# A change to a kernel

A Trainium2 kernel in raw Bass. Each change is traced through the code before it is run; then its result is given, and at the end why.

## The inputs

From the reference program:

~~~python
D_MODEL = 1024
BATCH = 1
SEQ = 256
DEPTH = 1
DEC_BATCH = 8
DEC_SEQ = 1
PAST_LEN = 2048
PAGE_SIZE = 128
POOL_WIDTH = 1024
POOL_WINDOWS = (2, 4, 8, 16)
POOL_GROUPS = len(POOL_WINDOWS)
POOL_GROUP_WIDTH = POOL_WIDTH // POOL_GROUPS
POOL_BUF = max(POOL_WINDOWS) - 1
RET_HEADS = 4
RET_QK_DIM = D_MODEL // RET_HEADS
RET_V_DIM = 2 * D_MODEL // RET_HEADS
RET_QK_WIDTH = RET_HEADS * RET_QK_DIM
RET_V_WIDTH = RET_HEADS * RET_V_DIM
RET_CHUNK = 128
ROPE_BASE = 10000.0
IN_SIZES = (POOL_WIDTH, RET_QK_WIDTH, RET_QK_WIDTH, RET_V_WIDTH, RET_V_WIDTH, D_MODEL, D_MODEL)
IN_WIDTH = sum(IN_SIZES)
IN_SPLITS = tuple(int(s) for s in np.cumsum(IN_SIZES)[:-1])
N_EXPERTS = 32
TOP_K = 4
D_EXPERT = D_MODEL
SWIGLU_LIMIT = 7.0
SWIGLU_ALPHA = 1.702
N_MOD = 6
EPS = 1e-6
kernel_name = "pool_retention_moe_adaln_decode_step"
_drawn_inputs = setup_inputs
def setup_inputs(seed: int = 0) -> dict:
    key = jax.random.key(seed)
    ks = jax.random.split(key, 24)
    f32 = jnp.float32
    D, E, F = D_MODEL, N_EXPERTS, D_EXPERT
    def nrm(k, shape, scale):
        return jax.random.normal(k, shape, f32) * scale
    return {
        "x_prompt": nrm(ks[0], (BATCH, SEQ, D), 1.0),
        "x_sample": nrm(ks[1], (DEC_BATCH, DEC_SEQ, D), 1.0),
        "c_prompt": nrm(ks[2], (BATCH, D), 1.0),
        "c_sample": nrm(ks[3], (DEC_BATCH, D), 1.0),
        "state_pool": nrm(ks[4], (DEPTH, DEC_BATCH, POOL_BUF, POOL_WIDTH), 1.0),
        "state_ret": nrm(ks[5], (DEPTH, DEC_BATCH, RET_HEADS, RET_QK_DIM, RET_V_DIM), 1.0),
        "w_ada": nrm(ks[6], (DEPTH, D, N_MOD * D), 0.5 * D ** -0.5),
        "b_ada": nrm(ks[7], (DEPTH, N_MOD * D), 0.02),
        "norm1_g": 1.0 + nrm(ks[8], (DEPTH, D), 0.1),
        "w_in": nrm(ks[9], (DEPTH, D, IN_WIDTH), D ** -0.5),
        "w_pool": nrm(ks[10], (DEPTH, POOL_GROUPS, POOL_GROUP_WIDTH, POOL_GROUP_WIDTH), POOL_GROUP_WIDTH ** -0.5),
        "pool_scale": 1.0 + nrm(ks[11], (DEPTH, POOL_WIDTH), 0.1),
        "w_up_pool": nrm(ks[12], (DEPTH, POOL_WIDTH, D), POOL_WIDTH ** -0.5),
        "w_up_ret": nrm(ks[13], (DEPTH, RET_V_WIDTH, D), RET_V_WIDTH ** -0.5),
        "w_out": nrm(ks[14], (DEPTH, D, D), D ** -0.5),
        "norm2_g": 1.0 + nrm(ks[15], (DEPTH, D), 0.1),
        "w_router": nrm(ks[16], (DEPTH, D, E), D ** -0.5),
        "b_router": nrm(ks[17], (DEPTH, E), 0.01),
        "w_expert_in": nrm(ks[18], (DEPTH, E, D, 2 * F), D ** -0.5),
        "b_expert_in": nrm(ks[19], (DEPTH, E, 2 * F), 0.01),
        "w_expert_out": nrm(ks[20], (DEPTH, E, F, D), F ** -0.5),
        "b_expert_out": nrm(ks[21], (DEPTH, E, D), 0.01),
        "final_norm_g": 1.0 + nrm(ks[22], (D,), 0.1),
    }
def setup_inputs(seed=0):
    import zlib
    import numpy as np
    out = dict(_drawn_inputs(seed))
    spreads = {}
    factors = {'pool_scale': 2.763, 'b_router': 7.716, 'b_expert_in': 29.991, 'b_expert_out': 36.611}
    for name, (base, spread) in spreads.items():
        noise = np.random.default_rng([zlib.crc32(name.encode()), seed]).standard_normal(out[name].shape)
        drawn = base * np.exp(spread * noise) if base else spread * noise
        out[name] = __import__('jax').numpy.asarray(drawn.astype(out[name].dtype))
    for name, factor in factors.items():
        out[name] = (out[name] * factor).astype(out[name].dtype)
    return out
~~~

## The kernel

This version passes the check below. Parts that the changes do not touch are left out, as marked.

~~~python
from contextlib import ExitStack
import numpy as np
import concourse.bass as bass
from concourse import mybir
F32 = mybir.dt.float32
F32R = mybir.dt.float32r
BF16 = mybir.dt.bfloat16
U32 = mybir.dt.uint32
I32 = mybir.dt.int32
ALU = mybir.AluOpType
ACT = mybir.ActivationFunctionType
AX = mybir.AxisListType.X
P = 128
D = 1024
KC = D // P
TP, TS = 256, 8
T = TP + TS
NB = 1 + TS
COL = 512
HEADS, QK, VD = 4, 256, 512
# ... lines 21 to 24 left out
BUF = 15
E = 32
TOPK = 4
LIMIT, ALPHA, EPS = 7.0, 1.702, 1e-6
PAST = 2048
GROUP = 32
ADA_CHUNKS = 12
ADA_FIRST = 4
ADA_TURNED = (7, 4, 7)
IN_BLOCKS = IN_W // COL
IN_ORDER = (0, 1, 4, 5, 2, 3, 6, 7, 8, 9, 10, 11, 12, 13, 14, 15, 16, 17)
PLAIN = 10
STATE_AT = [(11, 2), (11, 3)] + [(p, j) for p in range(12, 16) for j in range(3)] + [(16, 0), (16, 1)]
HEADS_AT = {(9, 3): (0,), (10, 1): (1, 2), (10, 2): (3,), (10, 3): (4,), (11, 0): (5, 6), (11, 1): (7,)}
SCORES_AT = {(9, 2): 0, (9, 3): 1, (10, 2): 2, (10, 3): 3}
SPOTS = 4
EARLY_STATES = 6
V_TURNED = (4, 7, 5, 6)
RING = 3
PAD = 16
EXT = PAD + TP
POOL_GW = D // len(WINDOWS)
SKIP = 4096.0
SLOTS = 32
SIDES = P // SLOTS
QUARTER = D // SIDES
OVERS = 8
ITEMS = E + T * TOPK // SLOTS
# ... lines 53 to 59 stand in the diff
GAMMA = [float(np.exp(np.log(np.float32(1) - np.float32(2) ** np.float32(-5 - h)))) for h in range(HEADS)]
TILES = [(0, P), (P, P), (TP, TS)]
CONST = {}
_at = 0
for _name, _w in [("ident", P), ("iota", P), ("selc", T), ("iota3", 3 * E), ("slotval", 3), ("over", 8), ("eye96", 36),
                  ("ones", P), ("upper", P), ("align", 1), ("cos", T), ("sin", T), ("decay", HEADS * TP), ("kdecay", 2 * HEADS),
                  ("sel", TS * P), ("eye8", TS * TS), ("cntinv", 4 * TP),
                  ("slot", P), ("skip", 1)]:
    CONST[_name] = (_at, _w)
    _at += _w
CONST_W = _at
EARLY_W = CONST["ones"][0] + P
def constant_table():
    t = np.zeros((P, CONST_W), np.float32)
    def put(name, a):
        a = np.asarray(a, np.float32).reshape(a.shape[0], -1)
        t[:a.shape[0], CONST[name][0]:CONST[name][0] + a.shape[1]] = a
    pos = np.concatenate([np.arange(TP), np.full(TS, PAST)]).astype(np.float32)
    inv = np.power(np.float32(10000.0), -np.arange(P, dtype=np.float32) / np.float32(P)).astype(np.float32)
    ang = (inv[:, None] * pos[None, :]).astype(np.float32)
    put("cos", np.cos(ang))
    put("sin", np.sin(ang))
    lg = np.log(1.0 - 2.0 ** (-5.0 - np.arange(HEADS)))
    j, i = np.arange(P)[:, None], np.arange(TP)[None, :]
    put("decay", np.stack([np.where(i >= j, np.exp(g * np.maximum(i - j, 0)), 0.0) for g in lg], 1))
    put("kdecay", np.stack([np.exp(g * (TP - 1 - (np.arange(P) + P * a))) for a in range(2) for g in lg], 1))
    put("ident", np.eye(P))
    put("upper", np.triu(np.ones((P, P)), 1))
# ... lines 88 to 101 left out
def trunk_kernel(nc, x_prompt, x_sample, c_prompt, c_sample, state_pool, state_ret, w_ada, b_ada, norm1_g, w_in,
# ... lines 103 to 105 left out
    moe_rows = nc.dram_tensor("moe_rows", (T, D), F32, kind="Internal").ap()
    kept_rows = nc.dram_tensor("kept_rows", (2, NB, D), F32, kind="Internal").ap()
    ctx = ExitStack()
    with ctx:
        top = [(nc.sbuf_base + 63) // 64 * 64]
        def at(name, shape, offset, dt=F32):
            return nc.alloc_sbuf_tensor_at(name, shape, dt, offset=offset)
# ... lines 113 to 118 left out
        dead_at = top[0] + 4 * CONST["ones"][0]
        ct = new("ct", [P, CONST_W])
        xT = new("xT", [P, KC, T])
# ... lines 122 to 183 left out
        xg = new("xg", [P, QUARTER])
        xgT = new("xgT", [P, 2, SIDES * SLOTS])
# ... lines 186 to 199 left out
        rows_at = top[0] = v_at
# ... lines 201 to 214 left out
        gate_side = new("gate_side", [P, QUARTER])
        last_i = new("last_i", [P, 1], I32)
        gate_sample = new("gate_sample", [SIDES * TS, QUARTER])
        out_rows = new("out_rows", [P, QUARTER])
        gated = new("gated", [P, QUARTER])
        slot_rows = new("slot_rows", [P, TP])
        slot_samples = new("slot_samples", [P, SIDES * TS])
        sample_sum = new("sample_sum", [SIDES * TS, QUARTER])
        slot_f = new("slot_f", [P, 1])
        zero_h = new("zero_h", [P, COL], BF16)
# ... lines 225 to 227 left out
        sample_rows = new("sample_rows", [SIDES * TS, QUARTER])
# ... lines 229 to 236 left out
        picked = new("picked", [P, 3, P])
        bias_sel = new("bias_sel", [96, SLOTS], BF16)
        slot_v = new("slot_v", [P, 3, E, 2])
        rankm = new("rankm", [P, 3, E])
        slot_u = new("slot_u", [P, 1], U32)
        slots_u = new("slots_u", [P, ITEMS + 1], U32)
        slots_w = new("slots_w", [P, ITEMS + 1])
        logits = new("logits", [P, 3, E])
        top8 = new("top8", [P, 3, 8])
        idx8 = new("idx8", [P, 3, 8], U32)
        idxf = new("idxf", [P, 3, 8])
        wk = new("wk", [P, 3, TOPK])
        wsum = new("wsum", [P, 3])
        rstd3 = new("rstd3", [P, 3])
        small = new("small", [P, 16])
        maskt = new("maskt", [P, 3, E])
        bias_out = new("bias_out", [96, SLOTS], BF16)
        upper_h = new("upper_h", [P, P], BF16)
        ones_h = new("ones_h", [P, P], BF16)
        mask_h = new("mask_h", [P, 3, E], BF16)
        sh_q = new("sh_q", [P, QUARTER])
        assert top[0] <= nc.sbuf_usable_end, (top[0], nc.sbuf_usable_end)
        ct_at = dead_at - 4 * CONST["ones"][0]
        kdec_late = at("kdec_late", [P, 2, QK], ct_at + 4 * CONST["cos"][0])
        v_late = at("v_late", [P, 2, VD], ct_at + 4 * CONST["cntinv"][0])
        late_stage = at("late_stage", [P, 2, VD], late_at)
        b_full = at("b_full", [96, 2 * D], v_at + 16384)
        b_full_out = at("b_full_out", [96, D], work + (G0 + 16) * T * 4)
# ... lines 265 to 271 stand in the diff
            a, w = CONST[name]
            return ct[0:rows, a:a + w]
        ident = const("ident")
        ones = const("ones")
        def over(ap, n):
            return ap.unsqueeze(1).broadcast_to([ap.shape[0], n, ap.shape[1]])
# ... lines 278 to 286 stand in the diff
        samples_ready = sem("samples_ready")
        gate_taken = sem("gate_taken")
        split_prepared, values_split = sem("split_prepared"), sem("values_split")
        mix_in, v_loaded = sem("mix_in"), sem("v_loaded")
        st_loaded, st_stored = [sem(f"st_loaded{i}") for i in range(SPOTS)], [sem(f"st_stored{i}") for i in range(SPOTS)]
        loaded = [sem(f"loaded{s}") for s in range(RING)]
        vec_turned, vec_copied = sem("vec_turned"), sem("vec_copied")
        x_turned, x_copied = sem("x_turned"), sem("x_copied")
        c_silu, c_turned, c_copied = sem("c_silu"), sem("c_turned"), sem("c_copied")
        pool_turned, pool_copied = sem("pool_turned"), sem("pool_copied")
        sq_ready, sq_summed = sem("sq_ready"), sem("sq_summed")
        var_ready, std_ready = sem("var_ready"), sem("std_ready")
        ada_ready, ada_staged, ada_turned, mod_ready = sem("ada_ready"), sem("ada_staged"), sem("ada_turned"), sem("mod_ready")
        normed, h_ready = sem("normed"), sem("h_ready")
        in_ready = sem("in_ready")
        even_taken, odd_taken = sem("even_taken"), sem("odd_taken")
        pool_step, pool_done = sem("pool_step"), sem("pool_done")
        tail_turned, tail_copied, tail_stored = sem("tail_turned"), sem("tail_copied"), sem("tail_stored")
        v_turned, v_copied = sem("v_turned"), sem("v_copied")
        rotated, mask_ready = sem("rotated"), sem("mask_ready")
        k_turned, k_copied = sem("k_turned"), sem("k_copied")
        scored, score_taken = sem("scored"), sem("score_taken")
        o_ready, o_taken = sem("o_ready"), sem("o_taken")
        state_ready, state_taken, state_stored = sem("state_ready"), sem("state_taken"), [sem("state_stored0"), sem("state_stored1")]
        late_stored = sem("late_stored")
        v_spread, outer_ready, s_updated = sem("v_spread"), sem("outer_ready"), sem("s_updated")
        so_done = sem("so_done")
        so_rows, so_turned, so_copied = sem("so_rows"), sem("so_turned"), sem("so_copied")
# ... lines 315 to 333 left out
        picked_ready, slots_ready, slots_taken = sem("picked_ready"), sem("slots_ready"), sem("slots_taken")
        bias_sel_ready, xg_ready, xg_turned, xgT_ready = sem("bias_sel_ready"), sem("xg_ready"), sem("xg_turned"), sem("xgT_ready")
# ... lines 336 to 338 left out
        paced = sem("paced")
        lin_ready = sem("lin_ready")
        last_rows_ready = sem("last_rows_ready")
        rows_in, gates_in = sem("rows_in"), sem("gates_in")
        sum_fed, combined = sem("sum_fed"), sem("combined")
# ... lines 344 to 470 left out
        def _(pe):
            def turn(out, in_):
                return nc.tensor.transpose(out, in_, ident[0:in_.shape[0], 0:in_.shape[0]])
# ... lines 474 to 782 left out
            for t in range(2):
                mm = nc.tensor.matmul(ps[:, 6, :], kdec_late[:, t, 0:P], v_late[:, t, :], start=(t == 0), stop=(t == 1))
            mm.then_inc(state_ready, 1)
            pe.wait_ge(rows_ready, 1)
            for t in range(2):
                mm = nc.tensor.matmul(ps[:, 0, :], kdec_late[:, t, P:2 * P], v_late[:, t, :], start=(t == 0), stop=(t == 1))
            mm.then_inc(state_ready, 1)
            COUNTS, ENDS, END = 0, 1, 1 + E
            pe.wait_ge(mask_sum, 1)
            for t in range(3):
                for k in range(t + 1):
                    mm = nc.tensor.matmul(ps[:, 5, t * E:(t + 1) * E], upper_h[:] if k == t else ones_h[:], mask_h[:, k, :],
                                          start=(k == 0), stop=(k == t))
            mm.then_inc(ranked, 1)
            pe.wait_ge(rows_ready, 2)
            pe.wait_ge(state_taken, EARLY_STATES + 1)
            for t in range(3):
                mm = nc.tensor.matmul(ps[0:E, 6, COUNTS:COUNTS + 1], mask_h[:, t, :], ones_h[:, 0:1], start=(t == 0), stop=(t == 2))
            mm.then_inc(counted, 1)
            def ends_counted():
                pe.wait_ge(items_summed, 1)
                for last, table in ((False, "upper"), (True, "ident")):
                    nc.tensor.matmul(ps[:, 6, ENDS:ENDS + E], item_nb[:], const(table, E)[:, 0:E], start=not last, stop=last)
                for last, table in ((False, "upper"), (True, "ident")):
                    mm = nc.tensor.matmul(ps[0:E, 6, END:END + 1], const(table, E)[:, 0:E], item_nb[:, 0:1], start=not last, stop=last)
                mm.then_inc(counted, 1)
            def items_due():
                pe.wait_ge(dues_ready, 1)
# ... lines 811 to 834 stand in the diff
                    if first and t < 2:
                        pe.wait_ge(rows_ready, 2 * t + 2)
                    elif first:
                        pe.wait_ge(last_rows_ready, 2)
                    for g in range(SIDES):
                        mm = nc.tensor.matmul(side(1, g)[:, 0:QUARTER], picked[0:n, t, 0:SLOTS], rows[0:n, t, g * QUARTER:(g + 1) * QUARTER],
                                              start=(t == 0), stop=(t == 2))
                mm.then_inc(xg_ready, 1)
            def pick(q, e):
                pe.wait_ge(picked_ready, 3 * q + 3)
                for t in range(3):
                    values = slot_v[:, t, 0, :] if e is None else slot_v[:, t, bass.ds(e, 1), :].rearrange("p a b -> p (a b)")
                    mm = nc.tensor.matmul(ps[:, 1, QUARTER:QUARTER + 2], picked[:, t, :], values, start=(t == 0), stop=(t == 2))
                mm.then_inc(slots_ready, 1)
            def turn_gathered(q):
                pe.wait_ge(xg_taken, q + 1)
                for a in range(2):
                    mm = turn(ps[:, 3, a * P:(a + 1) * P], xg[:].rearrange("s (p a) -> s a p", a=2)[:, a, :])
                mm.then_inc(xg_turned, 1)
            def side(bank, g):
                return ps[SLOTS * g:SLOTS * (g + 1), bank, :]
            def biases(q):
                pe.wait_ge(bias_sel_ready, q + 1)
                pe.wait_ge(hidden_taken, 2 * q + 2)
                for g in range(SIDES):
                    nc.tensor.matmul(side(0, g), bias_sel[:], bsplit[:, g * COL:(g + 1) * COL], start=True, stop=False)
            def hidden(j, e):
                pe.wait_ge(moe_loaded[j], e * 16 + 16)
                w = moe_ring[j][:].rearrange("p k n -> p (k n)").rearrange("p (a n) -> p a n", a=2)
                for a in range(2):
                    for g in range(SIDES):
# ... lines 866 to 868 left out
            def turn_hidden(q):
                pe.wait_ge(act_ready, q + 1)
                pe.sem_inc(paced, 1)
# ... lines 872 to 874 left out
            def outward(q, e):
                pe.wait_ge(out_bias_ready, q + 1)
                pe.wait_ge(eo_taken, q + 1)
                for g in range(SIDES):
                    nc.tensor.matmul(side(2, g)[:, 0:QUARTER], bias_out[:], bsplit_out[:, g * QUARTER:(g + 1) * QUARTER], start=True, stop=False)
                pe.wait_ge(act_taken, q + 1)
                for h in range(2):
                    pe.wait_ge(moe_loaded[4 + h], e * 16 + 16)
                    w = moe_ring[4 + h][:].rearrange("p k n -> p (k n)").rearrange("p (a n) -> p a n", a=4)
                    for a in range(4):
                        for g in range(SIDES):
                            mm = nc.tensor.matmul(side(2, g)[:, 0:QUARTER], actT[:, a, h * SLOTS:(h + 1) * SLOTS], w[:, a, g * QUARTER:(g + 1) * QUARTER],
# ... lines 887 to 902 left out
            pe.wait_ge(slots_taken, SLOT_STEPS)
# ... lines 904 to 907 left out
            def item(q, kept=False):
                before = pe.value_load(item_i[0:1, bass.ds(q - 1, 1)], min_val=0, max_val=E - 1)
                e = pe.value_load(item_i[0:1, bass.ds(q, 1)], min_val=0, max_val=E - 1)
                after = pe.value_load(item_i[0:1, bass.ds(q + 1, 1)], min_val=0, max_val=E - 1)
                biases(q)
                pe.wait_ge(xgT_ready, q + 1)
                hidden(0, e)
                turn_hidden(q - 1)
                hidden(1, e)
                outward(q - 1, before)
                gather(q + 1)
                hidden(2, e)
                hidden(3, e)
                if kept:
                    combine(0)
                turn_gathered(q + 1)
                pe.wait_ge(slots_taken, SLOT_STEPS * q + SLOT_STEPS)
                pick(q + 1, after)
            with pe.Fori(1, BEGIN_AT) as q:
                item(q)
            sums_begun()
            with pe.Fori(BEGIN_AT, prev) as q:
                item(q)
            item(prev, True)
            last = pe.value_load(item_i[0:1, bass.ds(prev + 1, 1)], min_val=0, max_val=E - 1)
            before = pe.value_load(item_i[0:1, bass.ds(prev, 1)], min_val=0, max_val=E - 1)
            biases(prev + 1)
            pe.wait_ge(xgT_ready, prev + 2)
            hidden(0, last)
            turn_hidden(prev)
            hidden(1, last)
# ... lines 939 to 957 stand in the diff
            mm.then_inc(combined, 1)
        @block.scalar
        def _(act_e):
            def load(dst, src, ready):
                act_e.dma_start(dst, src).then_inc(ready, 16)
            load(ct[:, 0:EARLY_W], consts[:, 0:EARLY_W], const_in)
            load(rows72[0:48], b_ada[0].rearrange("(a p) -> a p", p=P), vec_in)
            load(rows72[48:56], norm1_g[0].rearrange("(a p) -> a p", p=P), vec_in)
            load(rows72[56:64], norm2_g[0].rearrange("(a p) -> a p", p=P), vec_in)
            load(rows72[64:72], pool_scale[0].rearrange("(a p) -> a p", p=P), vec_in)
            load(spool[:], state_pool[0].rearrange("b t d -> (b t) d"), spool_in)
            act_e.wait_ge(c_in, 32)
            nc.scalar.activation(csil[:], crow[:], ACT.Silu).then_inc(c_silu, 1)
            for k in range(KC):
                act_e.wait_ge(x_turned, k + 1)
                nc.scalar.copy(xT[:, k, :], ps[:, k % 4, 0:T]).then_inc(x_copied, 1)
            def squares(base):
                for k in range(KC):
                    if k >= 2:
                        act_e.wait_ge(sq_summed, base + k - 1)
                    nc.scalar.activation(sq[:, k % 2, :], xT[:, k, :], ACT.Square).then_inc(sq_ready, 1)
                act_e.wait_ge(var_ready, 1)
                nc.scalar.activation(rstd[:], rstd[:], ACT.Sqrt).then_inc(std_ready, 1)
            def modulate(h, scale, shift0, count):
                act_e.wait_ge(normed, count)
                for k in range(KC):
                    nc.scalar.activation(h[:, k, 0:TP], h[:, k, 0:TP], ACT.Identity, bias=modT[:, shift0 + k, 0:1],
                                         scale=scale[:, k, 0:1]).then_inc(h_ready, 1)
# ... lines 986 to 1078 left out
            for k in range(KC):
# ... lines 1080 to 1082 left out
                nc.scalar.activation(xs[:, k, 0:TP], xT[:, k, 0:TP], ACT.Copy, scale=scale2[:, k, 0:1]).then_inc(xs_ready, 1)
                nc.scalar.activation(sq[:, k % 2, :], xT[:, k, :], ACT.Square).then_inc(sq_ready, 1)
# ... lines 1085 to 1096 left out
            act_e.sem_inc(eo_taken, 1)
# ... lines 1098 to 1100 left out
            def squash(q, last=False):
# ... lines 1102 to 1104 left out
                act_e.sem_inc(hidden_taken, 1)
# ... lines 1106 to 1112 left out
            def take_outward(q):
                act_e.wait_ge(chunk_used[5], q + 1)
                act_e.wait_ge(rows_free, q + 1)
                act_e.wait_ge(slots_taken, SLOT_STEPS * q + SLOT_STEPS)
                for g in range(SIDES):
                    side = slice(SLOTS * g, SLOTS * (g + 1))
                    mv = nc.scalar.activation(ostage[:, g * QUARTER:(g + 1) * QUARTER], ps[side, 2, 0:QUARTER], ACT.Copy, scale=slots_w[side, bass.ds(q, 1)])
                mv.then_inc(eo_taken, 1)
            take_gathered(0)
            def take_scaled(q):
                act_e.wait_ge(chunk_used[5], q + 1)
                act_e.wait_ge(slots_taken, SLOT_STEPS * q + SLOT_STEPS)
                nc.scalar.activation(out_rows[:], ps[:, 2, 0:QUARTER], ACT.Copy, scale=slots_w[:, bass.ds(q, 1)]).then_inc(eo_taken, 1)
            act_e.wait_ge(moe_cleared, 32)
            act_e.wait_ge(routes_ready, 1)
            prev = act_e.value_load(last_i[0:1, 0:1], min_val=E - 2, max_val=ITEMS - 2)
            squash(0)
            with act_e.Fori(1, prev) as q:
                take_hidden(q - 1)
                take_outward(q - 1)
                squash(q)
            take_hidden(prev - 1)
            take_scaled(prev - 1)
            squash(prev)
            take_hidden(prev)
            take_scaled(prev)
            squash(prev + 1, True)
            take_hidden(prev + 1)
            take_scaled(prev + 1)
            def square_rows(t):
                n = TILES[t][1]
                act_e.wait_ge(combined, SUM_ROWS if t < 2 else SUM_ALL)
                nc.scalar.activation(cut_rows(y_sq[t][0:n], t), summed(t), ACT.Square, accum_out=small[0:n, 2 + t:3 + t]).then_inc(y_squared, 1)
            def take_root(t):
                act_e.wait_ge(var_ready, 4 + t)
# ... lines 1148 to 1159 stand in the diff
            def step(ins):
                done[0] += 1
                ins.then_inc(dve_step, 1)
                dve.wait_ge(dve_step, done[0])
            tt, ts, stt, cp = nc.vector.tensor_tensor, nc.vector.tensor_scalar, nc.vector.scalar_tensor_tensor, nc.vector.tensor_copy
            step(nc.vector.memset(cT[:], 0.0))
            dve.wait_ge(c_turned, 1)
            cp(cT[:, :, 0:NB], ps[:, 7, 0:KC * NB].rearrange("p (k n) -> p k n", n=NB)).then_inc(c_copied, 1)
            dve.wait_ge(vec_turned, 1)
            cp(vecT[:], ps[:, 6, 0:72]).then_inc(vec_copied, 1)
            def norm(h, base):
                dve.wait_ge(sq_summed, base + KC)
                ts(rstd[:], ps[:, 6, 0:T], 1.0 / D, EPS, ALU.mult, ALU.add).then_inc(var_ready, 1)
                dve.wait_ge(std_ready, 1)
                step(nc.vector.reciprocal(rstd[:], rstd[:]))
                step(tt(h[:], xT[:], over(rstd[:], KC), ALU.mult))
            def modulate_samples(h, scale, shift0):
                step(tt(h[:, :, TP:T], h[:, :, TP:T], scale[:, :, 1:NB], ALU.mult))
                tt(h[:, :, TP:T], h[:, :, TP:T], modT[:, shift0:shift0 + KC, 1:NB], ALU.add).then_inc(samples_ready, 1)
            dve.wait_ge(x_copied, KC)
            norm(hT, 0)
            dve.wait_ge(vec_copied, 1)
            def stage_rows(b, ready):
                dve.wait_ge(ada_ready, ready)
                if b == 0:
                    cp(mod_stage[b][:], ps[:, 4 + b, :]).then_inc(ada_staged, 1)
                else:
                    dve.wait_ge(rows_biased, 16 * 8)
# ... lines 1188 to 1205 left out
            def rotate(first, scale):
                v = projT[:, first:first + KC, :].rearrange("p (h c) t -> p h c t", c=2)
                x1, x2 = v[:, :, 0, :], v[:, :, 1, :]
                cos, sin = over(const("cos"), HEADS), over(const("sin"), HEADS)
# ... lines 1210 to 1213 left out
                stt(x1, x1, scale, cos, ALU.mult, ALU.mult).then_inc(dve_step, 1)
                stt(x2, x2, scale, cos, ALU.mult, ALU.mult).then_inc(dve_step, 1)
# ... lines 1216 to 1221 left out
                dve.sem_inc(rotated, 1)
# ... lines 1223 to 1244 left out
            dve.sem_inc(pooled_s, 1)
# ... lines 1246 to 1280 left out
            def split_low(i):
# ... lines 1282 to 1285 left out
                dve.sem_inc(values_split, 1)
# ... lines 1287 to 1341 left out
            dve.sem_inc(o_normed, 1)
            take_pool_branch(4, KC)
            dve.wait_ge(up_taken, KC)
            for n in range(KC):
# ... lines 1346 to 1348 left out
                dve.sem_inc(up_taken, 1)
# ... lines 1350 to 1352 left out
                elif n == 2:
# ... lines 1354 to 1362 left out
                    dve.sem_inc(rb_taken, 1)
            dve.wait_ge(bias_split, 1)
            for n in range(KC):
# ... lines 1366 to 1369 left out
                step(stt(xT[:, n, 0:TP], ps[:, 4 + n % 2, 0:TP], modT[:, 16 + n, 0:1], xT[:, n, 0:TP], ALU.mult, ALU.add))
                tt(xT[:, n, TP:T], xT[:, n, TP:T], up_a[:, 0:TS], ALU.add).then_inc(x1_ready, 1)
                dve.wait_ge(x1_ready, n + 1)
                tt(xs[:, n, TP:T], xT[:, n, TP:T], scale2[:, n, 1:NB], ALU.mult).then_inc(xs_sample, 1)
# ... lines 1374 to 1380 left out
            dve.sem_inc(rstd3_ready, 1)
# ... lines 1382 to 1386 left out
            dve.sem_inc(exp_in, 1)
# ... lines 1388 to 1395 left out
            dve.sem_inc(mask_sum, 1)
# ... lines 1397 to 1399 left out
            dve.sem_inc(hidden_taken, 2)
# ... lines 1401 to 1409 left out
            dve.sem_inc(items_summed, 1)
            dve.wait_ge(xg_ready, 1)
            tt(xg[:], ps[:, 1, 0:QUARTER], sh_q[:], ALU.add).then_inc(xg_taken, 1)
# ... lines 1413 to 1416 left out
            step(nc.vector.memset(zero_h[:], 0.0))
            step(ts(last_i[:], ps[:, 6, E:1 + E], -2.0, None, ALU.add))
            dve.sem_inc(dues_ready, 1)
# ... lines 1420 to 1433 left out
            dve.sem_inc(routes_ready, 1)
# ... lines 1435 to 1438 left out
            def take_slots(q, at_q):
                dve.wait_ge(slots_ready, q + 1)
                ts(slots_u[:, at_q], ps[:, 1, QUARTER:QUARTER + 1], const("skip"), None, ALU.add).then_inc(slots_taken, 1)
                cp(slots_w[:, at_q], ps[:, 1, QUARTER + 1:QUARTER + 2]).then_inc(slots_taken, 1)
            def take_gathered(q):
                dve.wait_ge(xg_ready, q + 1)
                tt(xg[:], ps[:, 1, 0:QUARTER], sh_q[:], ALU.add).then_inc(xg_taken, 1)
            def make_act(q):
# ... lines 1447 to 1451 left out
                dve.sem_inc(hidden_taken, 1)
# ... lines 1453 to 1463 left out
                make_act(q)
                take_slots(q + 1, bass.ds(q + 1, 1))
            def spread_slots(q):
                step(cp(slot_f[:], slots_u[:, bass.ds(q, 1)]))
                for g in range(SIDES):
                    side = slice(SLOTS * g, SLOTS * (g + 1))
                    ts(slot_samples[side, TS * g:TS * (g + 1)], const("iota")[side, 0:TS], float(TP), slot_f[side], ALU.add, ALU.is_equal)
                ts(slot_rows[:, 0:P], const("iota"), slot_f[:], None, ALU.is_equal)
                ts(slot_rows[:, P:TP], const("iota"), float(P), slot_f[:], ALU.add, ALU.is_equal).then_inc(sum_fed, 1)
            def gate_outward(q):
                dve.wait_ge(eo_taken, q + 2)
                tt(gated[:], out_rows[:], gate_side[:], ALU.mult).then_inc(sum_fed, 1)
            def add_samples(i):
                dve.wait_ge(combined, SUM_SAMPLES[i])
                step(tt(sample_sum[:], sample_sum[:], ps[0:SIDES * TS, 2, QUARTER:2 * QUARTER], ALU.add))
            last = dve.value_load(item_i[0:1, bass.ds(prev + 1, 1)], min_val=0, max_val=E - 1)
            dve.wait_ge(slots_ready, prev + 1)
            choose(prev + 1, last)
            step(nc.vector.memset(slot_samples[:], 0.0))
            step(nc.vector.memset(sample_sum[:], 0.0))
            step(nc.vector.memset(small[:, 2:5], 0.0))
            spread_slots(prev - 1)
            take_gathered(prev + 1)
            dve.wait_ge(gates_in, 16 * 2 * SIDES)
            gate_outward(prev - 1)
            make_act(prev)
            take_slots(prev + 1, bass.ds(prev + 1, 1))
            add_samples(0)
# ... lines 1492 to 1502 stand in the diff
            spread_slots(prev + 1)
            gate_outward(prev + 1)
            def variance(t):
                dve.wait_ge(y_squared, t + 1)
                ts(small[:, 5 + t:6 + t], small[:, 2 + t:3 + t], 1.0 / D, EPS, ALU.mult, ALU.add).then_inc(var_ready, 1)
            def finish_rows(t):
                n = TILES[t][1]
                dve.wait_ge(std_ready, 5 + t)
                step(nc.vector.reciprocal(small[:, 5 + t:6 + t], small[:, 5 + t:6 + t]))
# ... lines 1512 to 1523 stand in the diff
            def step(ins):
                done[0] += 1
                ins.then_inc(pool_step, 1)
                pool.wait_ge(pool_step, done[0])
            tt, ts, cp = nc.gpsimd.tensor_tensor, nc.gpsimd.tensor_scalar, nc.gpsimd.tensor_copy
            pool.wait_ge(h_ready, KC)
            pool.dma_start(ct[:, EARLY_W:CONST_W], consts[:, EARLY_W:CONST_W]).then_inc(late_const, 16)
            for g in range(8):
                pool.dma_start(b_rows[g // 4][GROUP * (g % 4):GROUP * (g % 4 + 1)],
                               b_ada[:, 2 * D + g * COL:2 * D + (g + 1) * COL].broadcast_to([GROUP, COL])).then_inc(rows_biased, 16)
            pool.wait_ge(pool_turned, 2)
            step(nc.gpsimd.memset(ext[:, :, 0:PAD], 0.0))
            pool.wait_ge(even_taken, 4)
            pool.wait_ge(odd_taken, 4)
            pool.wait_ge(late_const, 16)
            step(cp(ext[:, :, PAD:EXT], projT[:, U0:U0 + KC, 0:TP]))
            step(cp(u_tail[:], projT[:, U0:U0 + KC, T - BUF - TS:T]))
            step(cp(extS[:, :, :, BUF], projT[:, U0:U0 + KC, TP:T]))
            step(tt(sum2[:, :, 1:EXT], ext[:, :, 1:EXT], ext[:, :, 0:EXT - 1], ALU.add))
            step(tt(sum4[:, :, 3:EXT], sum2[:, 2:8, 3:EXT], sum2[:, 2:8, 1:EXT - 2], ALU.add))
            step(tt(sum2[:, 4:8, 7:EXT], sum4[:, 2:6, 7:EXT], sum4[:, 2:6, 3:EXT - 4], ALU.add))
            step(tt(sum4[:, 4:6, 15:EXT], sum2[:, 6:8, 15:EXT], sum2[:, 6:8, 7:EXT - 8], ALU.add))
            for g, sums in enumerate((sum2[:, 0:2], sum4[:, 0:2], sum2[:, 4:6], sum4[:, 4:6])):
                w = sums[:, :, PAD:EXT]
                step(tt(w, w, over(const("cntinv")[:, g * TP:(g + 1) * TP], 2), ALU.mult))
                step(tt(projT[:, U0 + 2 * g:U0 + 2 * g + 2, 0:TP], w, ext[:, 2 * g:2 * g + 2, PAD:EXT], ALU.subtract))
            pool.sem_inc(pool_done, 1)
# ... lines 1551 to 1572 left out
            for g in range(SIDES):
                pool.dma_start(sh_q[SLOTS * g:SLOTS * (g + 1)], kept_rows[0, 0:1, g * QUARTER:(g + 1) * QUARTER].broadcast_to([SLOTS, QUARTER])).then_inc(rows_back, 16)
# ... lines 1575 to 1593 left out
            pool.sem_inc(bias_split, 1)
            step(nc.gpsimd.memset(b_full[:, 0:11 * P], 0.0))
            for i in range(2):
                pool.dma_start(moe_rows.rearrange("t n -> (t n)").rearrange("(p i n) -> p i n", p=96, i=2)[:, i, :], b_full[:, 0:11 * P]).then_inc(moe_cleared, 16)
            pool.wait_ge(moe_cleared, 32)
            pool.sem_inc(rows_free, 1)
# ... lines 1600 to 1607 left out
            for g in range(SIDES):
                cols = slice(g * QUARTER, (g + 1) * QUARTER)
                pool.dma_start(gate_side[SLOTS * g:SLOTS * (g + 1)], kept_rows[1, 0:1, cols].broadcast_to([SLOTS, QUARTER])).then_inc(gates_in, 16)
                pool.dma_start(gate_sample[TS * g:TS * (g + 1)], kept_rows[1, 1:NB, cols]).then_inc(gates_in, 16)
            prev = pool.value_load(last_i[0:1, 0:1], min_val=E - 2, max_val=ITEMS - 2)
            def bias_column(dst, e, ready):
                column = const("eye96", 96)[:, bass.ds(e, 1)]
                cp(dst[:], column.broadcast_to([96, SLOTS])).then_inc(ready, 1)
            def scatter(q, here):
                pool.wait_ge(eo_taken, q + 2)
                pool.sem_inc(paced, 1)
                cp(slot_u[:], slots_u[:, bass.ds(q, 1)]).then_inc(slot_u_ready, 1)
                bias_column(bias_out, here, out_bias_ready)
                pool.wait_ge(slot_u_ready, q + 1)
                pool.sem_inc(paced, 1)
                pool.indirect_dma_start(out=moe_rows, out_offset=bass.IndirectOffsetOnAxis(ap=slot_u[0:SLOTS, 0:1], axis=0),
                                        in_=ostage[:], in_offset=None,
                                        bounds_check=T - 1, oob_is_err=False, compute_op=ALU.add).then_inc(eo_stored, 16)
                pool.wait_ge(eo_stored, q * 16 + 16)
                pool.sem_inc(rows_free, 1)
            second = pool.value_load(item_i[0:1, 1:2], min_val=0, max_val=E - 1)
            pool.wait_ge(chunk_used[0], 1)
            pool.sem_inc(paced, 1)
            bias_column(bias_sel, second, bias_sel_ready)
            with pool.Fori(1, prev) as q:
                here = pool.value_load(item_i[0:1, bass.ds(q, 1)], min_val=0, max_val=E - 1)
                after = pool.value_load(item_i[0:1, bass.ds(q + 1, 1)], min_val=0, max_val=E - 1)
                pool.wait_ge(chunk_used[0], q + 1)
# ... lines 1636 to 1641 stand in the diff
            pool.sem_inc(paced, 1)
            bias_column(bias_sel, last, bias_sel_ready)
# ... lines 1644 to 1655 stand in the diff
_INS = ["x_prompt", "x_sample", "c_prompt", "c_sample", "state_pool", "state_ret", "w_ada", "b_ada", "norm1_g", "w_in",
        "w_pool", "pool_scale", "w_up_pool", "w_up_ret", "w_out", "norm2_g", "w_router", "b_router", "w_expert_in",
        "b_expert_in", "w_expert_out", "b_expert_out", "final_norm_g"]
_OUTS = [(1, TP, D), (TS, 1, D), (1, 1, BUF, D), (1, 1, HEADS, QK, VD), (1, TS, BUF, D), (1, TS, HEADS, QK, VD)]
def kernel(**inputs):
    import numpy as _np
    import concourse.bacc as _bacc
    from concourse import mybir as _mybir
    from concourse.bass_utils import run_bass_kernel_spmd as _run
    nc = _bacc.Bacc("TRN2", target_bir_lowering=False, num_devices=1)
    arrays, args = {}, []
    for name, a in [(n, inputs[n]) for n in _INS] + [("consts", constant_table())]:
        a = _np.ascontiguousarray(a)
        arrays[f"in_{name}_dram"] = a
        args.append(nc.dram_tensor(f"in_{name}_dram", a.shape, _mybir.dt.from_np(a.dtype), kind="ExternalInput").ap())
    for i, shape in enumerate(_OUTS):
        args.append(nc.dram_tensor(f"out_{i}_dram", shape, F32, kind="ExternalOutput").ap())
    trunk_kernel(nc, *args)
    r = _run(nc, [arrays], core_ids=[0])
    return tuple(r.results[0][f"out_{i}_dram"] for i in range(len(_OUTS)))
~~~

## The check

Each version is built for the chip and then run in the instruction-level simulator with its race detector on. The run must end, and the outputs must be finite and agree with the reference within bounds. A version can fail by a data race, a semaphore race, a deadlock, NaN or inf, wrong values, a read of memory that it has not written, or a refusal by the build. The simulator fills memory that was never written with NaN and refuses most reads of bytes that still belong to an earlier tile.

## Change 1, to the kernel above

~~~diff
--- before.py
+++ after.py
@@ -53,7 +53,7 @@
 SLOT_STEPS = 2
 DUES, BASES = 264, 384
 ACC = 4
-FED_OUT, FED_SAMPLES, FED_ROWS, FED_ALL = (2, 7, 10), (3, 8), 6, 11
+FED_OUT, FED_SAMPLES, FED_ROWS, FED_ALL = (2, 7, 10), (3, 8), (5, 6), 11
 BEGIN_AT = 24
 SUM_ROWS, SUM_SAMPLES, SUM_ALL = 5, (2, 4, 6), 7
 CHUNKS = 6
@@ -265,7 +265,7 @@
         b_part = at("b_part", [96, D], work + G0 * T * 4)
         b_half = at("b_half", [96, D], work + G0 * T * 4 + size([96, D]), BF16)
         y_out = [at(f"y_out{t}", [P, D], ring_at + 4096 * t) for t in range(3)]
-        y_in = [at(f"y_in{t}", [P, D], rows_at + 4096 * t) for t in range(2)]
+        y_in = [at(f"y_in{t}", [P, D], ct_at + 4 * CONST["cos"][0] + 4096 * t) for t in range(2)]
         y_sq = [at(f"y_sq{t}", [P, D], ring_at + 12288 + 4096 * t) for t in range(3)]
         ps = ctx.enter_context(nc.psum_tensor("ps", [P, 8, 512], F32))
         def const(name, rows=P):
@@ -278,9 +278,11 @@
         def each(ap, n):
             return ap.unsqueeze(2).broadcast_to([ap.shape[0], ap.shape[1], n])
         def summed(t):
-            return ps[:, ACC:ACC + SIDES, t * QUARTER:(t + 1) * QUARTER] if t < 2 else ps[0:TS, 0:2, :]
+            return ps[:, ACC + 2 * t:ACC + 2 * t + 2, :] if t < 2 else ps[0:TS, 0:2, :]
+        def sum_part(t, g):
+            return ps[:, ACC + 2 * t + g // 2, (g % 2) * QUARTER:(g % 2 + 1) * QUARTER]
         def cut_rows(ap, t):
-            return ap.rearrange("p (b n) -> p b n", b=SIDES if t < 2 else 2)
+            return ap.rearrange("p (b n) -> p b n", b=2)
         def sem(name):
             return ctx.enter_context(nc.semaphore(name))
         const_in, late_const, x_in, c_in, vec_in, spool_in = sem("const_in"), sem("late_const"), sem("x_in"), sem("c_in"), sem("vec_in"), sem("spool_in")
@@ -811,24 +813,29 @@
                 nc.tensor.matmul(ps[:, 1, DUES:DUES + ITEMS + 1], ones[0:E], item_due[:], start=True, stop=True)
                 nc.tensor.matmul(ps[:, 1, BASES:BASES + ITEMS + 1], item_nb[:], item_due[:], start=True, stop=True).then_inc(dues_summed, 1)
             def sums_begun():
+                for b in range(SIDES):
+                    nc.tensor.matmul(ps[:, ACC + b, :], zero_h[:, 0:P], zero_h[:], start=True, stop=False)
                 for g in range(SIDES):
-                    nc.tensor.matmul(ps[:, ACC + g, :], zero_h[:, 0:P], zero_h[:], start=True, stop=False)
                     for t in range(2):
                         for k in range(2):
-                            nc.tensor.matmul(ps[:, ACC + g, t * QUARTER + k * P:t * QUARTER + (k + 1) * P], xT[:, 2 * g + k, t * P:(t + 1) * P], ident, start=False, stop=False)
-            def rows_added():
-                pe.wait_ge(sum_fed, FED_ROWS)
-                for t in range(2):
-                    for g in range(SIDES):
-                        nc.tensor.matmul(ps[:, ACC + g, t * QUARTER:(t + 1) * QUARTER], ident, y_in[t][:, g * QUARTER:(g + 1) * QUARTER], start=False, stop=False)
+                            nc.tensor.matmul(sum_part(t, g)[:, k * P:(k + 1) * P], xT[:, 2 * g + k, t * P:(t + 1) * P], ident, start=False, stop=False)
+            def rows_added(t):
+                pe.wait_ge(sum_fed, FED_ROWS[t])
+                for g in range(SIDES):
+                    nc.tensor.matmul(sum_part(t, g), ident, y_in[t][:, g * QUARTER:(g + 1) * QUARTER], start=False, stop=False)
             def combine(i):
                 pe.wait_ge(sum_fed, FED_OUT[i])
-                for t in range(2):
+                for turn_at in range(2):
                     for g in range(SIDES):
+                        t = (turn_at + g) % 2
                         slots = slice(SLOTS * g, SLOTS * (g + 1))
-                        mm = nc.tensor.matmul(ps[:, ACC + g, t * QUARTER:(t + 1) * QUARTER], slot_rows[slots, t * P:(t + 1) * P], gated[slots], start=False, stop=(i == 2 and t == 1))
+                        mm = nc.tensor.matmul(sum_part(t, g), slot_rows[slots, t * P:(t + 1) * P], gated[slots], start=False, stop=(i == 2 and turn_at == 1))
                 mm.then_inc(combined, 1)
                 nc.tensor.matmul(ps[0:SIDES * TS, 2, QUARTER:2 * QUARTER], slot_samples[:], out_rows[:], start=True, stop=True).then_inc(combined, 1)
+            def residual(h):
+                nc.tensor.matmul(ps[0:TS, h, :], zero_h[:, 0:TS], zero_h[:], start=True, stop=False)
+                for k in range(4 * h, 4 * h + 4):
+                    nc.tensor.matmul(ps[0:TS, h, (k % 4) * P:(k % 4 + 1) * P], xT[:, k, TP:T], ident, start=False, stop=False)
             def gather(q, first=False):
                 pe.wait_ge(picked_ready, 3 * q + 3)
                 for t, (t0, n) in enumerate(TILES):
@@ -939,19 +946,20 @@
             pe.wait_ge(sum_fed, FED_SAMPLES[0])
             outward(prev, before)
             hidden(2, last)
+            rows_added(0)
+            pe.wait_ge(slots_taken, SLOT_STEPS * prev + 2 * SLOT_STEPS)
+            pe.sem_inc(paced, 1)
+            residual(1)
             hidden(3, last)
-            rows_added()
             combine(1)
+            rows_added(1)
             turn_hidden(prev + 1)
             pe.wait_ge(sum_fed, FED_SAMPLES[1])
             outward(prev + 1, last)
+            combine(2)
             pe.wait_ge(hidden_taken, 2 * prev + 6)
             pe.sem_inc(paced, 1)
-            for h in range(2):
-                nc.tensor.matmul(ps[0:TS, h, :], zero_h[:, 0:TS], zero_h[:], start=True, stop=False)
-            for k in range(KC):
-                nc.tensor.matmul(ps[0:TS, k // 4, (k % 4) * P:(k % 4 + 1) * P], xT[:, k, TP:T], ident, start=False, stop=False)
-            combine(2)
+            residual(0)
             pe.wait_ge(sum_fed, FED_ALL)
             for g in range(SIDES):
                 mm = nc.tensor.matmul(ps[0:TS, g // 2, (g % 2) * QUARTER:(g % 2 + 1) * QUARTER], ident[0:SIDES * TS, TS * g:TS * (g + 1)], sample_sum[:], start=False, stop=(g % 2 == 1))
@@ -1148,12 +1156,9 @@
                 nc.scalar.activation(small[:, 5 + t:6 + t], small[:, 5 + t:6 + t], ACT.Sqrt).then_inc(std_ready, 1)
             act_e.wait_ge(std_ready, 3)
             nc.scalar.activation(rstd3[:], rstd3[:], ACT.Sqrt).then_inc(std_ready, 1)
-            square_rows(0)
-            square_rows(1)
-            take_root(0)
-            square_rows(2)
-            take_root(1)
-            take_root(2)
+            for t in range(3):
+                square_rows(t)
+                take_root(t)
         @block.vector
         def _(dve):
             done = [0]
@@ -1492,11 +1497,12 @@
             dve.sem_inc(sum_fed, 1)
             spread_slots(prev)
             dve.wait_ge(late_in, 32)
-            dve.wait_ge(rows_in, 16 * (2 + SIDES))
+            dve.wait_ge(rows_in, 16 * 2)
             for t in range(2):
                 tt(y_in[t][:], y_in[t][:], gate_all[:], ALU.mult).then_inc(sum_fed, 1)
             gate_outward(prev)
             make_act(prev + 1)
+            dve.wait_ge(gates_in, 16 * 3 * SIDES)
             step(tt(sample_sum[:], sample_sum[:], sample_rows[:], ALU.add))
             add_samples(1)
             dve.sem_inc(sum_fed, 1)
@@ -1512,12 +1518,9 @@
                 stt(cut_rows(y_out[t][0:n], t), summed(t), small[0:n, 5 + t:6 + t], cut_rows(g_final[0:n], t), ALU.mult, ALU.mult).then_inc(y_ready, 1)
             add_samples(2)
             tt(sample_sum[:], sample_sum[:], gate_sample[:], ALU.mult).then_inc(sum_fed, 1)
-            variance(0)
-            variance(1)
-            finish_rows(0)
-            finish_rows(1)
-            variance(2)
-            finish_rows(2)
+            for t in range(3):
+                variance(t)
+                finish_rows(t)
         @block.gpsimd
         def _(pool):
             done = [0]
@@ -1636,6 +1639,8 @@
                 pool.sem_inc(paced, 1)
                 bias_column(bias_sel, after, bias_sel_ready)
                 scatter(q - 1, here)
+            for t in range(2):
+                pool.dma_start(y_in[t][:], moe_rows[t * P:(t + 1) * P]).then_inc(rows_in, 16)
             before = pool.value_load(item_i[0:1, bass.ds(prev, 1)], min_val=0, max_val=E - 1)
             last = pool.value_load(item_i[0:1, bass.ds(prev + 1, 1)], min_val=0, max_val=E - 1)
             pool.wait_ge(chunk_used[0], prev + 1)
@@ -1644,12 +1649,9 @@
             pool.wait_ge(eo_taken, prev + 1)
             pool.sem_inc(paced, 1)
             bias_column(bias_out, before, out_bias_ready)
-            pool.wait_ge(xg_ready, prev + 2)
-            pool.sem_inc(paced, 1)
-            for t in range(2):
-                pool.dma_start(y_in[t][:], moe_rows[t * P:(t + 1) * P]).then_inc(rows_in, 16)
+            pool.wait_ge(gates_in, 16 * 2 * SIDES)
             for g in range(SIDES):
-                pool.dma_start(sample_rows[TS * g:TS * (g + 1)], moe_rows[TP:T, g * QUARTER:(g + 1) * QUARTER]).then_inc(rows_in, 16)
+                pool.dma_start(sample_rows[TS * g:TS * (g + 1)], moe_rows[TP:T, g * QUARTER:(g + 1) * QUARTER]).then_inc(gates_in, 16)
             pool.wait_ge(eo_taken, prev + 2)
             pool.sem_inc(paced, 1)
             bias_column(bias_out, last, out_bias_ready)
~~~

### Trace

1. Hunks in order.
 - `FED_ROWS` 6 → (5, 6).
 - `y_in` moves from `rows_at` to the `cos` column of `ct`, 8192 bytes.
 - `summed`, `sum_part`, `cut_rows`: token tile t now owns banks 4+2t and 5+2t. Before, quarter g owned bank 4+g.
 - PE: `sums_begun`, `rows_added(t)`, `combine` with `(turn_at + g) % 2`, new `residual(h)`.
 - PE tail: `rows_added(0)`, a `slots_taken` wait and `residual(1)` come before `hidden(3, last)`; `rows_added(1)` follows `combine(1)`; `combine(2)` precedes the `hidden_taken` wait.
 - ACT and DVE: finish order is now per t. DVE `rows_in` wait 96 → 32, new `gates_in` wait 192.
 - Pool: `y_in` loads come right after the loop, the `xg_ready` wait goes, `sample_rows` loads count on `gates_in`.

2. `y_in` bytes. Offsets in words: ident 0, iota 128, selc 256, iota3 520, slotval 616, over 619, eye96 627, ones 663, upper 791, align 919, cos 920, sin 1184, decay 1448, kdecay 2472, sel 2480, eye8 3504, cntinv 3568, slot 4592, skip 4720. `y_in` covers 920 to 2968: cos, sin, decay, kdecay and part of sel. The tail still reads ident, iota, eye96, slot and skip, all outside. `kdec_late` (920 to 1432) overlaps. Its reads are the `state_ready` matmuls, before the MoE loop on PE; Pool reaches the load after `eo_taken`, which follows later PE work. `v_late` starts at 3568, clear. Whether another late tile sits at `dead_at` (word 663) is in omitted lines; no printed line puts one over these words.

3. Does the moved load read finished `moe_rows`? The loop's last trip is q = prev-1 and calls `scatter(prev-2, ...)`, which ends with `pool.wait_ge(eo_stored, q * 16 + 16)`. Scatters 0 to prev-2 have landed. Items prev-1, prev and prev+1 go through `combine`. The removed `xg_ready` wait guarded gather rows at `rows_at`; `y_in` no longer lies there. `sample_rows` has its own `new` allocation, made after `top[0] = v_at`. That the rows buffer sits at `rows_at` below it is inferred from the names.

4. `bias_out` after the removed wait: the write for `before` follows `eo_taken` ≥ prev+1 (item prev-1 taken), and the write for `last` follows prev+2. Both waits stay. `paced` is never waited on in the printed lines.

5. Semaphores. `rows_in` now gets 2 × 16 = 32, the whole total. `gates_in`: 8 loads give 128, Pool waits for 128 before issuing four more, total 192 = 16·3·4. So DVE's 128 cannot be met by a `sample_rows` increment standing in for a gate load. The Trainium skill warns that two DMAs in flight on one semaphore can satisfy a partial count; the Pool wait excludes that mix, and 192 and 32 are full totals.

6. `sum_fed` on DVE: `spread_slots(prev-1)` 1, `gate_outward` 2, samples 3, `spread_slots(prev)` 4, `y_in` 5 and 6, `gate_outward(prev)` 7, samples 8, `spread_slots(prev+1)` 9, gate 10, final 11. These match (2,7,10), (3,8), (5,6), 11.

7. Deadlock? PE now stops at `sum_fed` 5 before `hidden(3, last)`. DVE reaches 5 after `make_act(prev)`, `take_slots(prev+1)`, `add_samples(0)` (combined 2, from `combine(0)` earlier), `late_in` and `rows_in`. The printed ones need nothing from `hidden(3, last)`. Who issues `late_in`, and behind which wait, is in omitted lines; if its queue waits on the last chunk 3, a cycle would form. No line shows that. `slots_taken` ≥ 2·prev+4 equals `take_slots(0..prev+1)`, on DVE before `add_samples(0)`. `combine(2)` needs 10, hence `eo_taken` prev+3, fed by `outward(prev+1)`, just before it on PE.

8. Bank 1 for `residual(1)`. Earlier contents from the loop and tail are xg in columns 0:256 and slots at 256:258. `take_gathered(prev+1)` precedes `take_slots(prev+1)` on the strictly FIFO DVE, so the `slots_taken` wait covers both reads. `biases` fills all 512 columns of bank 0, so hidden sums evidently stay there; the `hidden` and `turn_hidden` output lines are omitted. Bank 1 has no later printed writer before the final sum. `residual(0)` keeps the `hidden_taken` 2·prev+6 wait: 2 initial + 2·(prev+2).

9. Accumulation. The skill says a starting matmul clears the written bits of the whole bank over its quadrants. Putting all four zeroing matmuls first means no later one clears a bank that already holds sums. `residual(h)` starts its bank once and ends at `stop=(g % 2 == 1)`. In `combine(2)` the last visit to every bank (6, 4, 7, 5) carries stop.

10. Order inside `combine`. The operands start at partition 32g, so each g is a row tile. Banks visited are 4, 6, 5, 7, 6, 4, 7, 5. Bank 6 is written by row tile 1 second and row tile 0 fifth; formerly each row tile had its own bank. The skill warns that different row tiles may not write one bank at the same time and that software must keep them apart. Is this ordered? Matmuls start and complete in order, and the fifth reuses row tile 0, so it follows the first, but nothing printed makes it wait for the second. On silicon the overlap is possible for a few ns. Both are writes from one PE queue with no semaphore between engines; whether the race detector compares row tiles within one queue, the Trainium skill does not say. It stays open as the main risk.

11. Values. Quarter g lands at bank g//2, half g%2, so column g·256 is contiguous in `[P, 2, 512]`; `cut_rows` with b=2 matches. `xT[:, 2g+k]` maps to k·128 within it. Shapes are legal.

12. Tail engines. `square_rows(0)` reads banks 4 and 5. `finish_rows(0)` reads them after `std_ready` 5, while ACT is at most in banks 6, 7 or 0, 1. This needs the new split, which supplies it. Both wait for combined 5, set by the last `combine(2)` sum, after `rows_added(1)`. PE then writes banks 2, 0 and 1 only. `var_ready` 4+t and `std_ready` 5+t alternate without a cycle.

13. `slot_rows` and `gated` are rewritten only after combined 2 and 4, since `add_samples(0)` and `(1)` stand between. `y_in` is multiplied before its increment and never reloaded.

14. Weighing: no certain fault follows from the printed lines. The riskiest new access is `combine`'s row tiles sharing a bank, a possible bank conflict; next come unseen tiles at `dead_at` and the `late_in` issuer. `y_in`'s early load closes on the `eo_stored` wait, `residual(1)` on `slots_taken`. A pass is the likelier forecast, a bank conflict second.

Verdict before the run: it passes the check (chance of passing: 66 in 100).

### Result

The version failed with a data race.

~~~text
PsumBankConflict: PSUM bank conflict (core 0): PE WRITE(ps) and the earlier PE WRITE(ps) both use PSUM bank 6, partitions 0-31, and nothing orders them: the earlier instruction is PE instruction #5784 and engine PE is only synchronized with PE instructions through #5766. PSUM collision: two Tensor Engine matmuls from different row tiles (stationary operands at SBUF partitions 32 and 0, tiling mode 32x128) write the same PSUM bank quadrant (partitions 0-127 and 0-127) without ordering. The PE array runs different row tiles of one tiling mode concurrently; on trn2 this is NRT error 1004 (PSUM_COLLISION) at 4 or more fp32 columns per matmul and silently wrong sums at 1-2 columns.
Prior Instruction I-3361 :  PE Matmult out=[dt.float32@ps_set+3328:[[4096, 128], [1, 256]]] in=[dt.float32@gated_132_set+8192:[[256, 32], [1, 256]], dt.float32@slot_rows_133_set+8320:[[256, 32], [1, 128]]] start_tensor_calc=False stop_tensor_calc=False tile_size=(32, 128) tile_position=(32, 0) 
Current Instruction I-3364 :  PE Matmult out=[dt.float32@ps_set+3072:[[4096, 128], [1, 256]]] in=[dt.float32@gated_132_set:[[256, 32], [1, 256]], dt.float32@slot_rows_133_set+128:[[256, 32], [1, 128]]] start_tensor_calc=False stop_tensor_calc=False tile_size=(32, 128) tile_position=(0, 0) 
~~~

## Trying a fix

Step 10 found it. In combine, PE #5784 is row tile 1's write to bank 6, the second matmul; current I-3364 is row tile 0's, the fifth. PE was synchronized only through #5766. A completion wait between the two rounds is needed, keeping the new bank layout.

~~~diff
--- before.py
+++ after.py
@@ -344,4 +344,5 @@
         rows_in, gates_in = sem("rows_in"), sem("gates_in")
         sum_fed, combined = sem("sum_fed"), sem("combined")
+        half_combined = sem("half_combined")
         y_squared, y_ready, y_stored = sem("y_squared"), sem("y_ready"), sem("y_stored")
         order = [("ada", n) for n in range(ADA_FIRST)]
@@ -831,4 +832,7 @@
                         slots = slice(SLOTS * g, SLOTS * (g + 1))
                         mm = nc.tensor.matmul(sum_part(t, g), slot_rows[slots, t * P:(t + 1) * P], gated[slots], start=False, stop=(i == 2 and turn_at == 1))
+                    if turn_at == 0:
+                        mm.then_inc(half_combined, 1)
+                        pe.wait_ge(half_combined, i + 1)
                 mm.then_inc(combined, 1)
                 nc.tensor.matmul(ps[0:SIDES * TS, 2, QUARTER:2 * QUARTER], slot_samples[:], out_rows[:], start=True, stop=True).then_inc(combined, 1)
~~~

Each round visits four distinct banks, one per row tile, and the wait on its fourth matmul orders round two after round one. Between calls, combined through DVE and sum_fed already gives order. The new semaphore counts 1, 2, 3 and waits only on matmuls already issued, so it adds no cycle. The semaphore budget is unlikely to bind. Remaining risk: a fault in the tail that this conflict hid, such as bank 1 or late_in. Chance of passing: 77 in 100.

The patched version passed the check.

The pass confirms that one wait between the rounds is enough order for the check, and that `residual(1)`, the moved `y_in` and `late_in` hid no second fault there; the patched version was not run on a chip. The patch cures the fault and keeps the bank layout. It gives up the overlap between round one and round two of `combine`. That the semaphore budget would not bind was a guess, which the build bore out.

## Why change 1 failed

The PSUM page of the Trainium skill decides the case: different row tiles may not write one bank and quadrant at the same time, and software must order them. Before the change each quarter g had its own bank, `ACC + g`, so within `combine` a bank met one row tile.

A chip would be harmed too: the page measured error 1004 at four or more fp32 columns, and these matmuls write 256.

The trace in hindsight. Step 10 reached the exact pair, "Bank 6 is written by row tile 1 second and row tile 0 fifth", and cited the rule that software must keep row tiles apart. It then left the matter open because "Both are writes from one PE queue with no semaphore between engines", and step 14 forecast a pass. Nothing supports that exemption: the rule is about row tiles inside the one PE array, so a single queue is exactly where it applies.

Step 14's "no certain fault follows from the printed lines" was therefore false: the visit order was complete on the page. Step 10's "for a few ns" was unsupported as well. Step 2's worry about `y_in` and step 7's about `late_in` concern lines that the patched version leaves as the change made them, and it failed on neither.

To carry over. When a change regroups PSUM sums, list for each bank the start partitions of the stationary operands that write it. Two different row tiles of one tiling mode that write one bank and quadrant need ordering between them, which PE queue order alone does not give.
